# A change to a kernel

A Trainium2 kernel in raw Bass. Each change is traced through the code before it is run; then its result is given, and at the end why.

## The inputs

From the reference program:

~~~python
D_MODEL = 1024
BATCH = 1
SEQ = 512
DEPTH = 1
DEC_BATCH = 8
DEC_SEQ = 16
PAST_LEN = 1024
CHUNK = 64
CONV_W = 4
LRU_WIDTH = 1024
LRU_HEADS = 8
LRU_BLOCK = LRU_WIDTH // LRU_HEADS
LRU_C = 8.0
D_INNER = 2 * D_MODEL
SSD_HEAD_DIM = 64
SSD_HEADS = D_INNER // SSD_HEAD_DIM
SSD_GROUPS = 4
HEADS_PER_GROUP = SSD_HEADS // SSD_GROUPS
D_STATE = 128
SSD_CONV_DIM = D_INNER + 2 * SSD_GROUPS * D_STATE
N_BRANCH = 2
FFN_DIM = 2816
EPS = 1e-6
IN_COLS = 2 * LRU_WIDTH + D_INNER + SSD_CONV_DIM + SSD_HEADS + N_BRANCH * D_MODEL
kernel_name = 'hybrid_rglru_ssd_macaron_stream_step'
~~~

The reference program's inputs, by name, type and shape:

~~~text
x_prompt: float32 [1, 512, 1024]
x_sample: float32 [8, 16, 1024]
state_lru_conv: float32 [1, 8, 3, 1024]
state_lru_h: float32 [1, 8, 1024]
state_ssd_conv: float32 [1, 8, 3, 3072]
state_ssd_h: float32 [1, 8, 32, 64, 128]
norm_ffn1_g: float32 [1, 1024]
ffn1_w_up: float32 [1, 1024, 5632]
ffn1_w_down: float32 [1, 2816, 1024]
norm_mix_g: float32 [1, 1024]
w_in: float32 [1, 1024, 9248]
b_gate: float32 [1, 2048]
lru_conv_w: float32 [1, 4, 1024]
lru_conv_b: float32 [1, 1024]
lru_w_rg: float32 [1, 8, 128, 128]
lru_b_rg: float32 [1, 1024]
lru_w_ig: float32 [1, 8, 128, 128]
lru_b_ig: float32 [1, 1024]
lru_lambda: float32 [1, 1024]
ssd_conv_w: float32 [1, 4, 3072]
ssd_conv_b: float32 [1, 3072]
ssd_dt_bias: float32 [1, 32]
ssd_A_log: float32 [1, 32]
ssd_D: float32 [1, 32]
ssd_norm_g: float32 [1, 2048]
w_br_lru: float32 [1, 1024, 1024]
w_br_ssd: float32 [1, 2048, 1024]
w_out: float32 [1, 1024, 1024]
norm_ffn2_g: float32 [1, 1024]
ffn2_w_up: float32 [1, 1024, 5632]
ffn2_w_down: float32 [1, 2816, 1024]
norm_final_g: float32 [1024]
~~~

## The kernel

This version passes the check below. Parts that the changes do not touch are left out, as marked.

~~~python
from contextlib import ExitStack
import concourse.bass as bass
from concourse import mybir
F32 = mybir.dt.float32
F32R = mybir.dt.float32r
ACT = mybir.ActivationFunctionType
ALU = mybir.AluOpType
P = 128
D_MODEL = 1024
SEQ, DEC_B, DEC_L = 512, 8, 16
TOK = SEQ + DEC_B * DEC_L
HALF = TOK // 2
KT = D_MODEL // P
NT = TOK // P
FFN = 2816
FFN_GROUPS = [8, 8, 6]
HEADS, HD, NS = 32, 64, 128
GROUPS, HPG = 4, 8
PAIRS = HPG // 2
D_INNER = 2048
CONV_TILES = KT + 24
COL_GATE, COL_Z, COL_XBC, COL_DT, COL_MIX = 1024, 2048, 4096, 7168, 7200
HIST = 3
BLOCKS, BLOCK = TOK // DEC_L, HIST + DEC_L
LAST = SEQ // DEC_L - 1
TAIL = HIST * (1 + DEC_B)
# ... lines 27 to 33 stand in the diff
SECOND = RUN_AT[1, 0]
KH = KT // 2
Q_PER, C_PER, SUM_PER, CUT_PER, U_PER = 7, 4, 3, 5, 3
Q1, Q5, Q6, Q2, Q7, Q3, Q4 = range(1, 8)
C_G1, C_S3, C_S2, C_UP1 = range(1, 5)
SUM_A, SUM_S2, SUM_S4 = range(1, 4)
CUT_S2, CUT_W1, CUT_S31, CUT_S4, CUT_W22 = range(1, 6)
U_UP2, U_GATE2, U_SCALED = 1, 2, 3
TN_ORDER = (0, 2, 1, 3)
def steps_before(tile):
    part, k = divmod(tile, sum(FFN_GROUPS))
    return part * (3 * sum(FFN_GROUPS) - PLAIN[0]) + (2 * k if k < PLAIN[0] else 3 * k - PLAIN[0])
FFN_UNITS = sum(UP_UNITS) + 8 * len(FFN_GROUPS)
PRE_OUTS = NT
U_FFN1, O_FFN1 = 0, PRE_OUTS
U_DT, O_DT = U_FFN1 + FFN_UNITS, O_FFN1 + FFN_UNITS
U_GL, O_GL = U_DT + 1, O_DT + 1
U_LRU, O_LRU = U_GL + 1, O_GL + 1
U_GRP, O_GRP = U_LRU + 2 * KT, O_LRU + 2 * KT
FILL = {0: ([("z", 0, 0), ("bl", 0)],
            [[("z", 0, 1)], [("z", 0, 2)], [("z", 0, 3)], [("bl", 4)]],
            [[("gl", 1), ("bl", 1)], [("bl", 2), ("xb", 1, 4)], [("bl", 3)], [("xb", 1, 5)]],
            ("bl", 5), ("bl", 6), ("bl", 7)),
        3: ([("z", 3, 0), ("br", 2, 0)],
            [[("z", 3, 1)], [("z", 3, 2)], [("z", 3, 3)], [("gs", 5)]],
            [[("br", 2, 1)], [("br", 2, 2)], [("gs", 4)], [("br", 2, 3)]],
            ("gl", 4), ("gs", 6), ("gl", 5))}
for g in (1, 2):
    FILL[g] = ([("z", g, 0), ("br", g - 1, 0)],
               [[("z", g, 1)], [("z", g, 2)], [("z", g, 3)], [("xb", g + 1, 5)]],
               [[("xb", g + 1, 4)], [("br", g - 1, 1)], [("br", g - 1, 2)], [("br", g - 1, 3)]],
               ("gs", 2 * g - 2), ("gs", 2 * g - 1), ("gl", g + 1))
LAST_UNITS = (("gl", 6), ("gl", 7), ("gs", 7))
GATE_AFTER = 2
LATE_GATES = tuple(FILL[g][-1][1] for g in range(GROUPS) if FILL[g][-1][0] == "gl")
def mixer_order():
    for k in (4, 5):
        yield ("xb", 0, k), 1, 1
    for g in range(GROUPS):
        for k in range(PAIRS):
            yield ("xb", g, k), 1, 1
        before, beside, behind, beside_last, middle, late = FILL[g]
        for name in before:
            yield name, 1, 2 if name[0] == "br" else 1
        for t in range(NT - 1):
            for name in beside[t] + behind[t]:
                yield name, 1, 2 if name[0] == "br" else 1
        yield beside_last, 1, 1
        yield ("new", g, 0), 0, 1
        yield middle, 1, 1
        yield ("new", g, 1), 0, 1
        yield late, 1, 1
        yield ("new", g, 2), 0, 1
    for name in LAST_UNITS:
        yield name, 1, 1
    for r in range(4):
        yield ("br", GROUPS - 1, r), 1, 2
U_AT, O_AT = {("gl", 0): U_GL}, {("gl", 0): O_GL}
U_OUT, O_OUT = U_GRP, O_GRP
for name, units, outs in mixer_order():
    U_AT[name], O_AT[name] = U_OUT, O_OUT
    U_OUT, O_OUT = U_OUT + units, O_OUT + outs
U_FFN2, O_FFN2 = U_OUT + KT, O_OUT + KT
U_END, O_FIN = U_FFN2 + FFN_UNITS, O_FFN2 + FFN_UNITS
TAIL_OUTS = 2
STACK = 4
TAIL_DMAS = 4 * STACK + 2
NORM_AT = 2
GBUF_AT = {name: n for n, name in enumerate(
    name for name in U_AT if name[0] == "gs" or name[0] == "gl" and name[1] >= GATE_AFTER)}
XB_AT = {name: n for n, name in enumerate(name for name in U_AT if name[0] == "xb")}
V_SCW, V_SCB, V_LCB = 0, 96, 120
V_LCW, V_BR, V_BI, V_LAM, V_NF1, V_NMIX, V_NF2, V_SNG, V_BG = (128 + x for x in (0, 32, 40, 48, 56, 64, 72, 80, 96))
V_NFIN = 128 + 112
V_SET1, V_END = 120, 248
SQG = PAIRS + 1
SQ_X, SQ_MIX, SQ_GRP, SQ_FFN2, SQ_FIN = 0, NT, NT + KT, NT + KT + GROUPS * SQG, NT + 2 * KT + GROUPS * SQG
XH_FFN1, XH_RAW, XH_MIX, XH_FFN2 = 0, KT, 2 * KT, 3 * KT
XN_MIX = 0
LV_P, LV_Q, LV_LA, LV_IX, LV_V, LV_U0, LV_AH, LV_U1, LV_A0, LV_SCAN, LV_Y = range(1, 12)
# ... lines 114 to 127 left out
sq_clear sq_done sq_part sq_added sq_summed ln_ready rs_act rs_step xn_done xh_done xl_done raw_v ff_th ff_s ff_hi ff_lo start_v start_a g1_in w_part0 w_part1 w_part2 w_part_hi w_part_lo g1_mm g1_cp hist_mm vec_mm
# ... lines 129 to 141 left out
def layer(nc, x_prompt, x_sample, state_lru_conv, state_lru_h, state_ssd_conv, state_ssd_h,
# ... lines 143 to 149 left out
    with ctx:
# ... lines 151 to 216 left out
                h0_rows = sb(first, "h0_rows", [DEC_B * KT, P])
# ... lines 218 to 220 left out
                s_hi = sb(seven, "s_hi", [P, 3, KH, P], F32R)
# ... lines 222 to 263 left out
            after = sb(sc, "after", [P, HPG, P])
# ... lines 265 to 320 left out
        def _(sp):
# ... lines 322 to 331 left out
            def load_ffn(u, o, ci, w_up, w_down, first):
                tile0 = 0
                for gi, n, uu, oo, _, ud, _ in ffn_plan(u, o, ci):
                    run, plain = run_of(u, gi), PLAIN[gi]
# ... lines 336 to 395 left out
            for g in range(GROUPS):
                for k in range(PAIRS):
                    load_xbc(g, k)
                before, beside, behind, beside_last, middle, late = FILL[g]
                load_fill(before)
                for t in range(NT - 1):
                    load_fill(beside[t] + behind[t])
# ... lines 403 to 586 left out
        def _(pe):
# ... lines 588 to 613 left out
            def ffn(u, o, ci, x_hi, x_lo, mid_hi, mid_lo, xh0, between, after):
                cut = ("xh_done", "xl_done", xh0, 0)
                for gi, n, uu, ou, cc, ud, od in ffn_plan(u, o, ci):
                    run, plain = run_of(u, gi), PLAIN[gi]
# ... lines 618 to 728 left out
            def first_rows():
                pe.wait_ge(s["params"], 16 * N_PARAMS)
                pe.wait_ge(s["g1_cp"], 1)
                n = STACK * DEC_B * HIST
                for j in range(CONV_TILES // STACK):
                    ins = pe.transpose(pn[1][:, j // 4, (j % 4) * n:(j % 4 + 1) * n],
                                       hist_rows[:, j, :], ident[0:n, 0:n])
                ins.then_inc(s["hist_mm"], 1)
                pe.wait_ge(s["rs_act"], 1)
                pe.wait_ge(s["rs_step"], 1)
                pe.transpose(pn[0][:, 0, 0:P], vec_rows[:, 0, :], ident[:, :]).then_inc(s["gates_mm"], 1)
                pe.transpose(pn[0][:, 0, P:P + V_SET1], vec_rows[0:V_SET1, 1, :], ident[0:V_SET1, 0:V_SET1])
                n = DEC_B * KT
                pe.transpose(pn[0][:, 1, 0:n], h0_rows[:, :], ident[0:n, 0:n]).then_inc(s["vec_mm"], 1)
# ... lines 743 to 756 left out
            ffn(U_FFN1, O_FFN1, 0, x_hi, x_lo, act_hi, act_lo, XH_FFN1, lambda: None, first_rows)
# ... lines 758 to 832 left out
            for g in range(GROUPS):
# ... lines 834 to 857 left out
                before, beside, behind, beside_last, middle, late = FILL[g]
# ... lines 859 to 862 left out
                fill(before)
                for t in range(NT - 1):
# ... lines 865 to 877 left out
                    fill(behind[t])
# ... lines 879 to 948 left out
            pe.wait_ge(s["rs_step"], 4 * (GROUPS + 1) + 1)
            for b in range(CONV_TILES // STACK):
                ins = pe.transpose(pn[0][0:STACK * TAIL, b // 4, (b % 4) * P:(b % 4 + 1) * P],
                                   tail[:, STACK * b:STACK * (b + 1), :].rearrange("p c r -> p (c r)"), ident[:, :])
            ins.then_inc(s["tail_mm"], 1)
            pe.wait_ge(s["ns_v"], GROUPS)
            pe.transpose(pn[1][0:(1 + DEC_B) * KT, 0, 0:P], h_tail[:, :, :].rearrange("p b k -> p (b k)"),
                         ident[:, :]).then_inc(s["tail_mm"], 1)
            with pe.Fori(0, KT // 2) as i:
                for k in range(2):
                    unit(U_OUT + k, O_OUT + k, 2, 2, i, act_hi, act_lo,
                         ready=("mh_done", "ml_done", 0, 0) if k == 0 else None)
            ffn(U_FFN2, O_FFN2, 22, x_hi, x_lo, act_hi, act_lo, XH_FFN2, last_sum, lambda: None)
            def to_rows(t):
                for k in range(KT):
                    ins = pe.transpose(fin_at[t][:, k // 4, (k % 4) * P:(k % 4 + 1) * P], x_gain[:, k, t * P:(t + 1) * P], ident[:, :])
                ins.then_inc(s["out_ready"], 1)
            pe.wait_ge(s["fin_g"], KT)
            to_rows(0)
            pe.wait_ge(s["out_free"], O_FIN - 1)
            to_rows(1)
            token_sums(1)
            pe.wait_ge(s["fin_g"], KT + 1)
            to_rows(2)
            pe.wait_ge(s["out_free"], O_FIN)
            pe.wait_ge(s["fin_v"], 6)
            to_rows(3)
            pe.wait_ge(s["y_a"], 1)
            to_rows(4)
        @block.scalar
        def _(act):
            def cut_weights(u, per, i):
                side = u % 2
                act.wait_ge(s[f"w_in{side}"], i * (8 * per) + 16 * (u // 2 + 1))
                act.activation(w_hi[:, side, :, :], w_raw[:, side, :, :], ACT.Copy).then_inc(s["w_hi_done"], 1)
            def take(u, o, per_u, per_o, i):
                act.wait_ge(s["out_ready"], i * per_o + (o + 1))
                cut_weights(u + 2, per_u, i)
            def square_tile(sq, side, src, dst=None):
                if not (isinstance(sq, int) and sq < 2):
                    act.wait_ge(s["sq_added"], sq - 1)
                act.activation(dst or squares[:, side, 0:src.shape[1]], src, ACT.Square).then_inc(s["sq_done"], 1)
            def norm_rstd(n, scale, tmp=rtmp[:, :], between=None):
                act.activation(ln_col[:, :], eps_col[:, :], ACT.Ln).then_inc(s["ln_ready"], 1)
                if between:
                    between()
                act.wait_ge(s["ln_ready"], n + 1)
                act.wait_ge(s["sq_summed"], n + 1)
                act.activation(halves(tmp), pn[0][:, :, 0:HALF], ACT.Ln, scale=scale,
                               bias=eps_col[:, 0:1]).then_inc(s["rs_act"], 1)
                act.wait_ge(s["rs_act"], n * 2 + 1)
                act.activation(rstd[:, :], tmp, ACT.Exp, scale=-0.5).then_inc(s["rs_act"], 1)
            def norm_cut(k):
                act.wait_ge(s["xn_done"], XN_MIX + k + 1)
                act.activation(act_hi[:, k, :], squares[:, k % 2, :], ACT.Copy).then_inc(s["xh_done"], 1)
            def ffn(u, o, ci, n_norm, mid_hi, final):
                f = int(final)
                norm_rstd(n_norm, 1.0 / D_MODEL)
                for k in range(KT):
                    if final and k == 0:
                        act.wait_ge(s["out_ready"], o)
                    act.activation(gained(k), resid[:, k, :], ACT.Copy,
                                   scale=v(V_NF2 + k) if final else g1[:, k:k + 1]).then_inc(s["xf_a"], 1)
                for gi, n, uu, ou, cc, ud, od in ffn_plan(u, o, ci):
                    run, plain = run_of(u, gi), PLAIN[gi]
                    def up_gate(i, ahead=True):
                        if ahead:
                            take(uu, ou, 2, 2, i)
                        act.wait_ge(s["out_free"], i * 2 + (ou + 1))
                        act.activation(ff_t[:, :], ff_g[:, :], ACT.Tanh, scale=0.5).then_inc(s["ff_th"], 1)
                    def up_hidden(i):
                        act.wait_ge(s["out_free"], i * 2 + (ou + 2))
                        act.activation(feature_tile(mid_hi, i), ff_h[:, :], ACT.Copy).then_inc(s["ff_hi"], 1)
                    def up_pair(i):
                        up_gate(i)
                        take(uu + 1, ou + 1, 2, 2, i)
                        up_hidden(i)
                    def cut_half_sums(*which):
                        for j in which:
                            act.wait_ge(s["tn_v"], 4 * f + TN_ORDER.index(j) + 1)
# ... lines 1029 to 1044 stand in the diff
                        before = [lambda: up_hidden(plain - 1)] if plain and i == 0 else []
                        seven_pair(run + i, cc + plain + i, plain + i, mid_hi, i == n - plain - 1, ud, od if i == 0 else None, before)
                    act.wait_ge(s["ff_s"], steps_before(cc + n))
                    act.activation(mid_hi[:, n - 1, :], ff_h[:, :], ACT.Copy).then_inc(s["ff_hi"], 1)
                    last = final and gi == len(FFN_GROUPS) - 1
                    if last:
                        act.wait_ge(s["tails_out"], 16 * TAIL_DMAS)
                    def down(i, k, ahead=True):
                        if ahead:
                            take(ud + k, od + k, 2, 2, i)
                        else:
                            act.wait_ge(s["out_ready"], i * 2 + (od + k + 1))
                        if gi == len(FFN_GROUPS) - 1:
                            act.wait_ge(s["out_free"], i * 2 + (od + k + 1))
                            square_tile(i * 2 + ((SQ_FIN if final else SQ_MIX) + k), k, feature_tile(resid, i * 2 + k))
                            if final:
                                act.activation(feature_tile(x_gain, i * 2 + k), feature_tile(resid, i * 2 + k), ACT.Copy,
                                               scale=v(i * 2 + (V_NFIN + k))).then_inc(s["fin_g"], 1)
                            else:
                                act.activation(feature_tile(x_hi, i * 2 + k), feature_tile(resid, i * 2 + k), ACT.Copy,
                                               scale=v(i * 2 + (V_NMIX + k))).then_inc(s["xh_done"], 1)
                    if gi == 0 and not final:
                        lru_decay()
                    if gi < len(FFN_GROUPS) - 1:
                        with act.Fori(0, KT // 2 - 1) as i:
                            for k in range(2):
                                down(i, k)
                        m = run_of(u, gi + 1)
                        cut_s2(m)
                        down(KT // 2 - 1, 0, False)
                        cut_w1(m)
                        cut_s31(m)
                        down(KT // 2 - 1, 1, False)
                        cut_s4(m)
                    else:
                        with act.Fori(0, KT // 2 - (1 if last else 0)) as i:
                            for k in range(2):
                                down(i, k)
                    if last:
                        act.activation(ln_col[:, :], eps_col[:, :], ACT.Sqrt).then_inc(s["ln_ready"], 1)
                        k = KT - 2
                        act.wait_ge(s["out_free"], od + k + 1)
                        square_tile(SQ_FIN + k, 0, resid[:, k, :])
                        act.activation(x_gain[:, k, :], resid[:, k, :], ACT.Copy, scale=v(V_NFIN + k)).then_inc(s["fin_g"], 1)
                        act.wait_ge(s["sq_added"], SQ_FIN + KT - 2)
                        for h in range(2):
                            part = slice(h * HALF, (h + 1) * HALF)
                            if h == 0:
                                act.wait_ge(s["fin_r"], 1)
                            else:
                                token_root(0)
                                act.wait_ge(s["out_free"], O_FIN)
                            act.activation(squares[:, 1, part], resid[:, KT - 1, part], ACT.Square).then_inc(s["fin_sq"], 1)
                            act.activation(x_gain[:, KT - 1, part], resid[:, KT - 1, part], ACT.Copy,
                                           scale=v(V_NFIN + KT - 1)).then_inc(s["fin_g"], 1)
            def cut_s2(m):
                act.wait_ge(s["st_sum"], SUM_PER * m + SUM_S2)
                act.activation(s_hi[:, 2, :, :], more_sums(0), ACT.Copy).then_inc(s["st_hi"], 1)
            def cut_w1(m):
                act.wait_ge(s[f"st_in{m % 2}"], 64 * (m // 2 + 1))
                act.activation(w_hi[:, side(m), :, :].rearrange("p (s k) c -> p s k c", s=2), raw_blocks(m)[0], ACT.Copy).then_inc(s["st_hi"], 1)
            def cut_s31(m):
                act.wait_ge(s["st_sum"], SUM_PER * m + SUM_A)
                act.activation(s_hi[:, 0:2, :, :].rearrange("p s k c -> p s (k c)"), s_raw[:, :, 0:KH * P], ACT.Copy).then_inc(s["st_hi"], 1)
            def cut_s4(m):
                act.wait_ge(s["st_sum"], SUM_PER * m + SUM_S4)
                act.activation(w_hi[:, side(m, 1), KH:KT, :], more_sums(1), ACT.Copy).then_inc(s["st_hi"], 1)
            def cut_w22(m):
                act.activation(w_hi[:, side(m, 1), 0:KH, :], raw_blocks(m)[1][:, 0], ACT.Copy).then_inc(s["st_hi"], 1)
            def seven_pair(m, tile, j, mid_hi, end, ud, ob, before):
                two, one = banks(m)
                up1, x, g1_, g2 = two[:, 0, 0:HALF], two[:, 1, 0:HALF], one[:, 0, 0:HALF], one[:, 1, 0:HALF]
                def q(step):
                    act.wait_ge(s["st_q"], Q_PER * m + step)
                q(Q1)
                if ob is not None:
                    act.wait_ge(s["out_free"], ob)
                act.activation(g1_, x, ACT.Copy).then_inc(s["st_c"], 1)
                for step in before:
                    step()
# ... lines 1125 to 1180 left out
            def first_rows():
                act.wait_ge(s["hist_mm"], 1)
                act.activation(tail[:, :, HIST:TAIL].rearrange("p (b c) w -> p b c w", b=2),
                               pn[1][:, :, 0:384].rearrange("p b (c w) -> p b c w", c=16), ACT.Copy)
                act.wait_ge(s["vec_mm"], 1)
                for two in range(2):
                    half = slice(two * HD, (two + 1) * HD)
                    act.activation(d_skip[half, :], d_row[half, two::2], ACT.Copy)
                act.activation(h0_lru[:, :, :].rearrange("p k b -> p b k"),
                               pn[0][:, 1, 0:KT * DEC_B].rearrange("p (b k) -> p b k", b=DEC_B), ACT.Copy)
                act.activation(vec[:, :], pn[0][:, 0, 0:V_END], ACT.Copy).then_inc(s["start_v"], 1)
# ... lines 1192 to 1377 left out
            for g in range(GROUPS):
                before, beside, behind, beside_last, middle, late = FILL[g]
                for k in range(PAIRS):
                    xbc(g, k)
                fill(before[:1])
                decays(g, 0)
                held = before[1:]
                for t in range(NT):
# ... lines 1386 to 1395 left out
                    if t < NT - 1:
                        fill(beside[t] + behind[t][:-1])
                        decays(g, t + 1)
                        held = behind[t][-1:]
# ... lines 1400 to 1501 left out
        def _(dve):
# ... lines 1503 to 1509 left out
            def take(u, o, per_u, per_o, i, ahead=True):
                if ahead:
                    cut_weights(u + 2, per_u, i)
                dve.wait_ge(s["out_ready"], i * per_o + (o + 1))
            def clear_sum(n):
                dve.memset(rvar[:, :], 0.0).then_inc(s["sq_clear"], 1)
                dve.wait_ge(s["sq_clear"], n + 1)
            def add_square(sq, side, n=TOK):
                dve.wait_ge(s["sq_done"], sq + 1)
                dve.tensor_tensor(rvar[:, 0:n], rvar[:, 0:n], squares[:, side, 0:n], ALU.add).then_inc(s["sq_added"], 1)
                dve.wait_ge(s["sq_added"], sq + 1)
            def norm_scale(n, scale, t=rtmp[:, :], between=None, amid=None):
                var, r = rvar[:, :], rstd[:, :]
                def step(j, ins):
                    ins.then_inc(s["rs_step"], 1)
                    dve.wait_ge(s["rs_step"], n * 4 + j)
                dve.wait_ge(s["rs_act"], n * 2 + 1)
                step(1, dve.tensor_scalar(halves(var), pn[0][:, :, 0:HALF], -0.5 * scale, -0.5 * EPS, ALU.mult, ALU.add))
                if between:
                    between()
                dve.wait_ge(s["rs_act"], n * 2 + 2)
                step(2, dve.tensor_tensor(t, var, r, ALU.mult))
                if amid:
                    amid()
                step(3, dve.tensor_tensor(t, t, r, ALU.mult))
                step(4, stt(r, t, 1.5, r, ALU.add, ALU.mult))
            def norm_tile(k):
                if k >= 2:
                    norm_rest(k - 2)
                    dve.wait_ge(s["xl_done"], XH_MIX + (k - 1))
                stt(squares[:, k % 2, :], resid[:, k, :], v(V_NMIX + k), rstd[:, :], ALU.mult, ALU.mult).then_inc(s["xn_done"], 1)
            def norm_rest(k):
                dve.wait_ge(s["xh_done"], XH_MIX + (k + 1))
                dve.tensor_tensor(act_lo[:, k, :], squares[:, k % 2, :], act_hi[:, k, :].bitcast(F32),
                                  ALU.subtract).then_inc(s["xl_done"], 1)
            def scale_raw(o):
                dve.wait_ge(s["out_ready"], o + 1)
                dve.tensor_tensor(out(o), out(o), halves(rstd[:, :]), ALU.mult).then_inc(s["raw_v"], 1)
            def ffn(u, o, ci, n_norm, mid_hi, mid_lo, final):
                norm_scale(n_norm, 1.0 / D_MODEL)
                dve.wait_ge(s["rs_step"], n_norm * 4 + 4)
                f = int(final)
                for gi, n, uu, ou, cc, ud, od in ffn_plan(u, o, ci):
                    run, plain = run_of(u, gi), PLAIN[gi]
                    def up_gate(i, first=False, ahead=True):
                        take(uu, ou, 2, 2, i, ahead and not first)
                        dve.tensor_tensor(halves(ff_g[:, :]), halves(rstd[:, :]), out(ou), ALU.mult).then_inc(s["out_free"], 1)
                        if first:
                            cut_weights(uu + 2, 2, i)
                        dve.wait_ge(s["ff_th"], i + (cc + 1))
                        stt(ff_a[:, :], ff_t[:, :], 1.0, ff_g[:, :], ALU.add, ALU.mult).then_inc(s["ff_s"], 1)
                        dve.wait_ge(s["ff_s"], i * 2 + steps_before(cc) + 1)
                        dve.tensor_tensor(ff_a[:, :], ff_a[:, :], rstd[:, :], ALU.mult).then_inc(s["ff_s"], 1)
                    def up_hidden(i, ahead=True):
                        take(uu + 1, ou + 1, 2, 2, i, ahead)
                        dve.wait_ge(s["ff_s"], i * 2 + steps_before(cc) + 2)
                        dve.tensor_tensor(halves(ff_h[:, :]), halves(ff_a[:, :]), out(ou + 1), ALU.mult).then_inc(s["out_free"], 1)
                    def up_lo(i):
                        dve.wait_ge(s["ff_hi"], i + (cc + 1))
                        dve.tensor_tensor(feature_tile(mid_lo, i), ff_h[:, :], feature_tile(mid_hi, i).bitcast(F32),
                                          ALU.subtract).then_inc(s["ff_lo"], 1)
                    def half_sums(*which):
                        for j in which:
                            at = TN_ORDER.index(j)
                            if at == 0:
                                dve.wait_ge(s["xf_a"], KT * (f + 1))
                            if at > 1:
                                dve.wait_ge(s["tn_v"], 4 * f + at)
                            dst = t_raw[:, j, :, :]
                            if j == 0:
                                ins = dve.tensor_tensor(dst, gained_half(0, 0), gained_half(0, 1), ALU.subtract)
                            elif j == 2:
                                ins = dve.tensor_tensor(dst, gained_half(1, 1), gained_half(0, 1), ALU.subtract)
                            elif j == 1:
                                ins = stt(dst, t_raw[:, 2, :, :], -1.0, gained_half(0, 0), ALU.mult, ALU.subtract)
                            else:
                                ins = stt(dst, t_raw[:, 1, :, :], -1.0, gained_half(1, 0), ALU.mult, ALU.subtract)
                            ins.then_inc(s["tn_v"], 1)
                    def half_sums_lo(*which):
                        for j in which:
                            dve.wait_ge(s["tn_hi"], 4 * f + TN_ORDER.index(j) + 1)
                            dve.tensor_tensor(t_lo[:, j, :, :], t_raw[:, j, :, :], t_hi[:, j, :, :].bitcast(F32),
# ... lines 1592 to 1619 stand in the diff
                    seven_out(run + n - plain - 1, cc + n - 1)
                    cut_weights(ud + 1, 0, 0)
                    seven_lo(cc + n - 1, mid_hi, mid_lo, n - 1)
                    last = final and gi == len(FFN_GROUPS) - 1
                    def down(i, k, ahead=True):
                        take(ud + k, od + k, 2, 2, i, ahead)
                        r = halves(feature_tile(resid, i * 2 + k))
                        stt(r, out(od + k), 0.25, r, ALU.mult, ALU.add).then_inc(s["out_free"], 1)
                        if gi == len(FFN_GROUPS) - 1:
                            add_square(i * 2 + ((SQ_FIN if final else SQ_MIX) + k), k)
                            if not final:
                                dve.wait_ge(s["xh_done"], i * 2 + (XH_RAW + k + 1))
                                stt(feature_tile(x_lo, i * 2 + k), feature_tile(resid, i * 2 + k), v(i * 2 + (V_NMIX + k)),
                                    feature_tile(x_hi, i * 2 + k).bitcast(F32), ALU.mult, ALU.subtract).then_inc(s["xl_done"], 1)
                    if gi == 0 and not final:
                        lru_decay()
                    if gi < len(FFN_GROUPS) - 1:
                        with dve.Fori(0, KT // 2 - 1) as i:
                            for k in range(2):
                                down(i, k)
                        m = run_of(u, gi + 1)
                        add_blocks(m)
                        cut_s2(m)
                        down(KT // 2 - 1, 0, False)
                        cut_w1(m)
                        cut_s31(m)
                        down(KT // 2 - 1, 1, False)
                    else:
                        clear_sum(GROUPS + 2 if final else 0)
                        if not final:
                            dve.wait_ge(s["const"], N_CONST)
                            dve.wait_ge(s["st_q"], Q_PER * (run + n - plain))
                            dve.tensor_tensor(after[:, :, :], le_mask[:, 0:1, :].to_broadcast([P, HPG, P]),
                                              ident[:, :].unsqueeze(1).to_broadcast([P, HPG, P]), ALU.subtract).then_inc(s["after_v"], 1)
                        with dve.Fori(0, KT // 2 - (1 if last else 0)) as i:
                            for k in range(2):
                                down(i, k)
                    if last:
                        down(KT // 2 - 1, 0, False)
                        for h in range(2):
                            part = slice(h * HALF, (h + 1) * HALF)
                            r = resid[:, KT - 1, part]
                            if h == 0:
                                dve.wait_ge(s["fin_half"], 1)
                                stt(r, out(O_FIN - 1)[:, h, :], 0.25, r, ALU.mult, ALU.add).then_inc(s["fin_r"], 1)
                            else:
                                token_scale(0)
                                dve.wait_ge(s["out_ready"], O_FIN)
                                stt(r, out(O_FIN - 1)[:, h, :], 0.25, r, ALU.mult, ALU.add).then_inc(s["out_free"], 1)
                            dve.wait_ge(s["fin_sq"], h + 1)
                            dve.tensor_tensor(rvar[:, part], rvar[:, part], squares[:, 1, part], ALU.add).then_inc(s["fin_add"], 1)
                            token_var(h)
            def add_blocks(m):
                w1, w2, both = raw_blocks(m)
                base = SUM_PER * m
                dve.wait_ge(s[f"st_in{m % 2}"], 64 * (m // 2 + 1))
                if m:
                    dve.wait_ge(s["st_lo"], CUT_PER * (m - 1) + CUT_S4)
                pair_sums = s_raw[:, :, 0:KH * P].rearrange("p s (k c) -> p s k c", k=KH)
                chained("st_sum", base, dve.tensor_tensor(pair_sums, both, w2[:, 1:2].to_broadcast([P, 2, KH, P]), ALU.add), SUM_A)
                chained("st_sum", base, dve.tensor_tensor(more_sums(0), sums(1), w1[:, 0], ALU.add), SUM_S2)
                dve.tensor_tensor(more_sums(1), more_sums(0), w1[:, 1], ALU.add).then_inc(s["st_sum"], 1)
            def cut_done(m, step):
                dve.wait_ge(s["st_hi"], CUT_PER * m + step)
            def cut_s2(m):
                cut_done(m, CUT_S2)
                dve.tensor_tensor(s_lo[:, 2, :, :], more_sums(0), s_hi[:, 2, :, :].bitcast(F32), ALU.subtract).then_inc(s["st_lo"], 1)
            def cut_w1(m):
                cut_done(m, CUT_W1)
                dve.tensor_tensor(w_lo[:, side(m), :, :].rearrange("p (s k) c -> p s k c", s=2), raw_blocks(m)[0],
                                  w_hi[:, side(m), :, :].bitcast(F32).rearrange("p (s k) c -> p s k c", s=2), ALU.subtract).then_inc(s["st_lo"], 1)
            def cut_s31(m):
                cut_done(m, CUT_S31)
                dve.tensor_tensor(s_lo[:, 0:2, :, :].rearrange("p s k c -> p s (k c)"), s_raw[:, :, 0:KH * P],
                                  s_hi[:, 0:2, :, :].bitcast(F32).rearrange("p s k c -> p s (k c)"), ALU.subtract).then_inc(s["st_lo"], 1)
            def cut_s4(m):
                cut_done(m, CUT_S4)
                dve.tensor_tensor(w_lo[:, side(m, 1), KH:KT, :], more_sums(1), w_hi[:, side(m, 1), KH:KT, :].bitcast(F32), ALU.subtract).then_inc(s["st_lo"], 1)
            def cut_w22(m):
                cut_done(m, CUT_W22)
# ... lines 1700 to 1910 left out
            def lru_gate(m, ahead=None):
                if m in LATE_GATES:
# ... lines 1913 to 1915 left out
                    if ahead:
                        ahead()
# ... lines 1918 to 1923 left out
                else:
# ... lines 1925 to 1934 left out
                    if ahead:
                        ahead()
                cut_behind(("gl", m))
            def lru_branch(m, ahead=None):
                ready_mix(("bl", m))
                if m >= GATE_AFTER:
# ... lines 1941 to 1944 left out
                    if ahead:
                        ahead()
# ... lines 1947 to 2003 left out
            for g in range(GROUPS):
                before, beside, behind, beside_last, middle, late = FILL[g]
# ... lines 2006 to 2074 left out
                held = before[1:]
                fill(before[:1])
# ... lines 2077 to 2079 left out
                for t in range(NT - 1):
# ... lines 2081 to 2084 left out
                    held = behind[t][-1:]
                    if t == NT - 2:
                        outputs(t, lambda: begin(held[0]))
                    else:
                        outputs(t)
                        fill(behind[t][:-1])
# ... lines 2091 to 2236 left out
~~~

## The check

Each version is built for the chip and then run in the instruction-level simulator with its race detector on. The run must end, and the outputs must be finite and agree with the reference within bounds. A version can fail by a data race, a semaphore race, a deadlock, NaN or inf, wrong values, a read of memory that it has not written, or a refusal by the build. The simulator fills memory that was never written with NaN and refuses most reads of bytes that still belong to an earlier tile.

## Change 1, to the kernel above

~~~diff
--- before.py
+++ after.py
@@ -27,7 +27,7 @@
 EPS = 1e-6
 TINY = 1e-30
 GELU_C, GELU_A = 0.7978845608028654, 0.044715
-PLAIN = [4, 0, 0]
+PLAIN = [2, 0, 0]
 UP_UNITS = [2 * n for n in PLAIN]
 RUNS = tuple((f, gi) for f in range(2) for gi in range(len(FFN_GROUPS)))
 RUN_AT = {run: sum(FFN_GROUPS[gi] - PLAIN[gi] for _, gi in RUNS[:n]) for n, run in enumerate(RUNS)}
@@ -1029,16 +1029,14 @@
                             act.activation(t_hi[:, j, :, :], t_raw[:, j, :, :], ACT.Copy).then_inc(s["tn_hi"], 1)
                     if plain:
                         up_pair(0)
-                        up_pair(1)
                         cut_half_sums(*TN_ORDER)
-                        up_pair(2)
-                        if not final:
-                            first_rows()
                         cut_s2(run)
                         act.wait_ge(s["out_ready"], ou + 2 * plain - 1)
                         up_gate(plain - 1, False)
                         cut_w1(run)
                         cut_s31(run)
+                        if not final:
+                            first_rows()
                         act.wait_ge(s["out_ready"], ou + 2 * plain)
                         cut_s4(run)
                     for i in range(n - plain):
@@ -1592,28 +1590,22 @@
                                               ALU.subtract).then_inc(s["tn_lo"], 1)
                     if plain:
                         up_gate(0, True)
-                        up_hidden(0)
-                        up_lo(0)
                         if final:
                             dve.wait_ge(s["tails_out"], 16 * TAIL_DMAS)
                             dve.wait_ge(s["hp_out"], 16 * GROUPS)
                         half_sums(*TN_ORDER[:2])
-                        up_gate(1)
+                        up_hidden(0)
+                        up_lo(0)
                         half_sums(*TN_ORDER[2:])
-                        up_hidden(1)
-                        up_lo(1)
-                        up_gate(2)
-                        half_sums_lo(0, 1)
-                        up_hidden(2)
-                        up_lo(2)
-                        half_sums_lo(2, 3)
+                        half_sums_lo(0)
                         add_blocks(run)
                         cut_s2(run)
-                        up_gate(3, ahead=False)
+                        up_gate(1, ahead=False)
                         cut_w1(run)
                         cut_s31(run)
-                        up_hidden(3, False)
-                        before, behind = lambda: up_lo(3), None
+                        half_sums_lo(1)
+                        up_hidden(1, False)
+                        before, behind = lambda: (up_lo(1), half_sums_lo(2)), lambda: half_sums_lo(3)
                     for i in range(n - plain):
                         seven_pair(run + i, cc + plain + i, plain + i, mid_hi, mid_lo, i == n - plain - 1, ud, i == 0,
                                    (before, behind) if plain and i == 0 else None)
~~~

### Trace

1. The diff, hunk by hunk.
- `PLAIN = [2, 0, 0]`: changes `UP_UNITS`, `RUN_AT`, `steps_before`, `FFN_UNITS` and all unit and output bases.
- ACT `if plain:` block: drops two `up_pair` calls and moves `first_rows()` (reads `pn[0]`, `pn[1]`, `d_row`; writes `tail`, `vec`, `h0_lru`, `d_skip`) to after `cut_s31(run)`.
- DVE `if plain:` block: drops gates 1, 2 and their hidden parts, interleaves `half_sums`, and defers `half_sums_lo` 1, 2, 3, the last two through `before` and `behind`, the latter formerly `None`. Semaphores: `tn_v`, `tn_hi`, `tn_lo`, `ff_*`, `out_free`, `st_*`.

2. Do the derived numbers keep their parities? `UP_UNITS[0]` goes from 8 to 4 and `FFN_UNITS` from 32 to 28. `U_DT` is 28 instead of 32, and `O_DT` is 33 instead of 37. Every shift after FFN1 is 4, and after FFN2 it is 8, so any side taken modulo 2 or 4 is unchanged. Runs: 6+8+6 = 20 per FFN, so `RUN_AT` is 0, 6, 14, 20, 26, 34, where it was 0, 4, 12, 18, 22, 30. All are even as before; `m % 2` in `st_in` starts each group at 0. `SECOND` is 20.

3. `steps_before` with `PLAIN[0]` = 2: tiles 0, 1, 2, 3 give 0, 2, 4, 7; tile 22 gives 64 = 2·2 + 20·3. A plain tile makes two `ff_s` increments on DVE, a seven tile three by this formula. ACT's closing wait at `cc + n` = 8 asks 22 = 2·2 + 6·3. The count agrees.

4. Weights of the four plain units. ACT `up_pair(0)`: `take(uu, …)` waits `out_ready` 1 and cuts unit 2; `take(uu + 1, …)` waits for 2 and cuts unit 3. DVE: `up_gate(0, True)` cuts unit 2 after its output wait, and `up_hidden(0)` with `ahead` true cuts unit 3. Then `up_gate(1, ahead=False)` and `up_hidden(1, False)` cut nothing. Each of the four units is cut exactly once on each engine, so no `w_hi_done` is missing. On ACT `up_gate(plain - 1, False)` is likewise gate 1.

5. Do ACT and DVE block each other? DVE gate 0 waits `ff_th` 1; ACT gives it after `out_free`. DVE then does `half_sums(0, 2)`, needing `xf_a` = 8, which ACT issued before the group. ACT at `up_hidden(0)` waits `out_free` ou+2; DVE's `up_hidden(0)` follows those two sums, which wait on nothing later. DVE `up_lo(0)` needs `ff_hi` 1, then `half_sums(1, 3)`. ACT's `cut_half_sums` needs `tn_v` 1 to 4, now all available. `half_sums_lo(0)` needs `tn_hi` 1. `add_blocks` feeds ACT `cut_s2`, and DVE `cut_s2` follows. ACT waits `out_ready` ou+3 (unit 2, already cut), then `out_free` ou+3 from DVE gate 1; DVE waits `ff_th` 2. `cut_w1` and `cut_s31` pair up. No cycle in these printed lines.

6. `tn_v` and `tn_lo` orders. Sums are issued 0, 2, 1, 3; j=1 waits `tn_v` 2 before reading `t_raw[2]`, and j=3 waits 3 before reading `t_raw[1]`. The low parts still come in the order 0, 1, 2, 3, so a count on `tn_lo` means the same parts as before. `half_sums_lo(1)` waits `tn_hi` 3, `(2)` waits 2, `(3)` waits 4; ACT has issued all four before `cut_s2`.

7. The `ff_*` scratch. DVE gate 1 rewrites `ff_g` after `ff_th` 1 was seen. ACT rewrites `ff_t` after `out_free` ou+3, which follows DVE's waited `ff_s` 1. `ff_a` is rewritten by gate 1 after `up_lo(0)` saw `ff_hi` 1, which ACT posts only after `up_hidden(0)` completed its read of `ff_a`. `ff_h` is rewritten by `up_hidden(1)` after ACT's read of it, known through the same `ff_hi`. ACT's second `up_hidden(1)` sits in `before` with `out_free` ou+4. The chain holds.

8. Reuse of weight sides. `cut_w1(run)` follows ACT's `out_ready` ou+3 and DVE's gate 1, so unit 2 has finished with its side. `cut_s4(run)` follows `out_ready` ou+4 on ACT, with unit 3 done. `side` itself is left out, but both units have finished by the matching waits.

9. `first_rows` on ACT. The PE transposes into all four banks of `pn[0]` and `pn[1]`. Formerly ACT drained them before `cut_s2`, so any `st_hi` implied the drain. Now S2, W1 and S31 are announced before it. Can the PE start Q1 of run 0 into a `pn` bank under ACT's read? That would be the PSUM collision the Trainium skill's PSUM page describes for two engines in one bank and quadrant. `banks` is left out. Evidence: ACT waits `out_free` ≥ `ob` before writing `g1_`, only on the first tile of a group, so the `one` pair of an even run lies in output banks. A tile takes `two` and `one`, four banks; two alternating tiles fill the eight. In later groups `cut_w1` comes after `down(…, 0)` and `cut_s4` after `down(…, 1)`, fitting an even run held wholly in the two output pairs: `x` where `down` 0 was freed, `g1_` where `down` 1 was. Then `pn` belongs to odd runs. Run 1 needs `st_hi` past 5, and ACT posts `cut_s4` of run 0 only after issuing `first_rows`; its later activations complete in queue order behind those reads. On that layout the drain comes first. A mixed layout would race; the printed lines do not show one.

10. Can `first_rows` hang? ACT waits `hist_mm` and `vec_mm`. The PE's call place inside `ffn` is left out; in the passing code it had to precede anything needing `cut_s2`, so it comes before the seven tiles. Its waits (`params`, `g1_cp`, `rs_act`, `rs_step`) are met early. All plain units are already cut, so the PE reaches it unless a tile index was written there as a number. `vec` is first read later: FFN1 scales with `g1`, and the printed `lru_decay` call comes after `cut_s4`.

11. The deferred low parts. `before` now returns a tuple, but only its calls matter. `up_lo(1)` needs `ff_hi` 2, posted by ACT after its Q1 copy; Q1 uses no difference operand if it is the plain product. `half_sums_lo(2)` and `(3)` then serve later products. DVE's `seven_pair` is left out; the `behind` hook exists there, and whether the PE waits for `tn_lo` part by part is not shown. A single early wait for all four could stall, but nothing printed says so.

12. In the second FFN DVE's `tails_out` and `hp_out` waits precede `up_hidden(0)`. The tail transposes are issued by the PE before that `ffn`, and the printed ACT code before its first pair has no tail duty depending on `up_hidden(0)`. No cycle appears.

13. Weighing: the counts, cuts and scratch orders close by printed lines. The riskiest access is ACT's late read of `pn` beside the first seven tile; the `out_free` wait on `ob` and the position before `cut_s4(run)` point to separate banks. Next comes the `behind` hook, a possible deadlock. Forecast: the version passes, with a PSUM race as the main alternative.

Verdict before the run: it passes the check (chance of passing: 69 in 100).

### Result

The version failed with a data race.

~~~text
RaceCondition: Single-core race (core 0)
WRITE(s_hi) without proper synchronization with prior op READ(h0_rows) which is PE instruction #150, but this WRITE is only synchronized with PE instructions through #139.
Prior Instruction I-1377 :  PE Matmult out=[dt.float32@pn0_set+512:[[1024, 128], [1, 64]]] in=[dt.float32@ident_set:[[128, 64], [1, 64]], dt.float32@h0_rows_set:[[128, 64], [1, 128]]] start_tensor_calc=True stop_tensor_calc=True is_transpose=True tile_size=(64, 128) tile_position=(0, 0)  update:S[vec_mm]++1
Current Instruction I-11927 : ACT Activation wait:S[st_sum]>=2 out=[dt.float32r@s_hi_set+1024:[[1536, 128], [1, 512]]] in=[dt.float32@squares_set:[[1280, 128], [1, 512]], 0, 1, 0] func=ActivationFunctionType.Copy  update:S[st_hi]++1
~~~

## Trying a fix

ACT's write of `s_hi`, waiting on `st_sum` 2, is `cut_s2(run)`. It is ordered only behind PE instruction #139, while #150, the transpose of `h0_rows` that posts `vec_mm`, may still read. The message makes both tensors share bytes. `first_rows` on the PE issues 8 + 2 + 1 = 11 transposes, so #140 to #150 are likely exactly these, directly behind unit 1. ACT's only wait on `vec_mm` stands in its own `first_rows()`, which the change moved from before `cut_s2(run)` to after `cut_s31(run)`. A repair must order the PE's reads before `s_hi` and DVE's later `s_lo`. A bare `vec_mm` wait would cover the PE, but leave ACT's reads of `d_row` and `pn` behind `st_hi`. Moving the call back before `cut_s2(run)` covers both.

~~~diff
--- before.py
+++ after.py
@@ -1031,4 +1031,6 @@
                         up_pair(0)
                         cut_half_sums(*TN_ORDER)
+                        if not final:
+                            first_rows()
                         cut_s2(run)
                         act.wait_ge(s["out_ready"], ou + 2 * plain - 1)
@@ -1036,6 +1038,4 @@
                         cut_w1(run)
                         cut_s31(run)
-                        if not final:
-                            first_rows()
                         act.wait_ge(s["out_ready"], ou + 2 * plain)
                         cut_s4(run)
~~~

ACT now sees `vec_mm` 1 before it writes `s_hi`, and `st_hi` carries that order to DVE. No count changes. The PE transposes need only `params`, `g1_cp`, `rs_act` 1 and `rs_step` 1, and likely follow unit 1, so the earlier wait should not block. The remaining risk is a second fault in the shortened plain part: another reused buffer written earlier than before, or the deferred `half_sums_lo` calls through left-out hooks. That risk is moderate. Chance of passing: 80 in 100.

The patched version passed the check.

The run confirms that the patch cures the race in the simulator; the patched version was not run on a chip. It orders more than the message needs: the `tail`, `d_skip`, `h0_lru` and `vec` copies also precede `cut_s2(run)` again, which gives up the move of `first_rows()`. "must order the PE's reads before `s_hi` and DVE's later `s_lo`" is shown for `s_hi` only. The PE call place was guessed.

## Why change 1 failed

The deciding rule is that a region reused by another engine needs a wait that covers its last reader, directly or through other engines. It rests on the message and on the Trainium skill's architecture page, by which engines synchronize only through semaphores. Before the change, ACT's `act.wait_ge(s["vec_mm"], 1)` stood ahead of `cut_s2(run)` and protected these lines. A chip is exposed too: if ACT gets ahead, PE transposes overwritten rows into the LRU start state. How often that happens was not measured.

The trace in hindsight. Step 9 went wrong. It noted that formerly "any `st_hi` implied the drain", but followed the move of `first_rows()` only through `pn[0]` and `pn[1]`. Step 10 treated the waits on `hist_mm` and `vec_mm` only as possible hangs, not as the order they had given to ACT's later SBUF writes.

No step visited the allocations. The printed `sb(first, "h0_rows", …)` and `sb(seven, "s_hi", …)` name two scopes, whose reuse of space was a question to ask. Setting ACT's `cut_s2` write beside PE's `h0_rows` read would then have shown `vec_mm` as the order to look for. The names alone do not prove that the scopes overlap: the allocation lines are left out, and only the message shows that the two tensors share bytes.

Step 9's bank layout was a conjecture and no ground for closing. The patched version drains before `cut_s2(run)` again, so its pass does not test that layout under a late drain. Step 13 was wrong to say that the scratch orders close by printed lines, since it had not compared buffers across scopes, and its forecast failed with that. Its other worry, the `behind` hook, is still in the patched version and did not deadlock in that run. The recounts in steps 2 and 3 hold. Two small slips did not decide the case. Step 1 says that all unit and output bases change, but `U_FFN1` and `O_FFN1` stay. Step 4 gives ACT's waits as `out_ready` 1 and 2, where the code asks `ou + 1` and `ou + 2`.

To carry over. When a block containing semaphore waits is moved later on an engine, list every access that now precedes those waits, and every access on another engine that took its order from them. For each one, check whether it conflicts with an access that the waits had covered, on the same buffer or on another buffer that shares its bytes, and whether another wait still orders the two.
